# A change to a kernel

A Trainium2 kernel in raw Bass. Each change is traced through the code before it is run; then its result is given, and at the end why.

## The inputs

From the reference program:

~~~python
D_MODEL = 1024
BATCH = 1
SEQ = 1024
DEPTH = 2
GRID_W = 64
CTX_LEN = 256
MLA_HEADS = 8
MLA_NOPE = 64
MLA_ROPE = 32
MLA_V = 64
MLA_QK = MLA_NOPE + MLA_ROPE
MLA_WIDTH = MLA_HEADS * MLA_V
Q_RANK = 256
KV_RANK = 128
SC_WIDTH = 256
SC_K = 3
CF_WIDTH = 256
CF_K = 31
D_MIX = MLA_WIDTH + SC_WIDTH + CF_WIDTH
IN_SPLITS = (Q_RANK, KV_RANK, MLA_ROPE, MLA_WIDTH, SC_WIDTH, SC_WIDTH, SC_WIDTH, SC_WIDTH, 2 * CF_WIDTH, CF_WIDTH)
D_IN = Q_RANK + KV_RANK + MLA_ROPE + MLA_WIDTH + 4 * SC_WIDTH + 3 * CF_WIDTH
ROPE_THETA = 10000.0
Q_BLOCK = 128
EPS = 1e-6
LN_EPS = 1e-5
DEPTH_2 = 1
N_MOD = 6
ADA_SCALE = 0.5
DN_ALPHA = (2 * DEPTH_2) ** 0.25
DN_BETA = (8 * DEPTH_2) ** -0.25
SSD_HEADS = 8
SSD_HEAD_DIM = 64
SSD_INNER = SSD_HEADS * SSD_HEAD_DIM
SSD_GROUPS = 2
SSD_STATE = 128
SSD_CONV = 3
SSD_CHUNK = 128
SSD_XBC = SSD_INNER + 2 * SSD_GROUPS * SSD_STATE
RWKV_HEADS = 4
RWKV_HEAD_DIM = 64
RWKV_WIDTH = RWKV_HEADS * RWKV_HEAD_DIM
RWKV_DECAY_LORA = 64
GLA_HEADS = 4
def setup_inputs(seed=0):
    out = dict(first_inputs(seed))
    for name, value in second_inputs(seed + 1).items():
        if name != "x":
            out[name + "_2"] = value
    return out
def setup_inputs(seed=0):
    import zlib
    import numpy as np
    out = dict(_drawn_inputs(seed))
    spreads = {}
    factors = {'ctx': 3.96,
     'q_norm_w': 8.0,
     'kv_norm_w': 6.849,
     'q_head_norm_w': 8.0,
     'k_head_norm_w': 8.0,
     'cf_conv_b': 5.34,
     'cf_ln_w': 6.617,
     'cf_ln_b': 7.927,
     'cf_pw_b': 4.92,
     'ctx_2': 5.488,
     'c_ctx_2': 6.443,
     'ssd_conv_b_2': 23.3,
     'ssd_dt_bias_2': 81.76,
     'ssd_a_log_2': 2.678,
     'ssd_d_2': 38.528,
     'ssd_norm_w_2': 13.641,
     'rwkv_w2_2': 8.0,
     'rwkv_a0_2': 8.0,
     'rwkv_a2_2': 4.832,
     'rwkv_kk_2': 25.874,
     'rwkv_ka_2': 4.675,
     'rwkv_rk_2': 4.234,
     'rwkv_lnx_w_2': 36.89,
     'rwkv_lnx_b_2': 200.0,
     'gla_gu_2': 5.805,
     'gla_gb_2': 4.408,
     'gla_norm_w_2': 29.616,
     'ln2_b_2': 2.804}
    for name, (base, spread) in spreads.items():
        noise = np.random.default_rng([zlib.crc32(name.encode()), seed]).standard_normal(out[name].shape)
        drawn = base * np.exp(spread * noise) if base else spread * noise
        out[name] = jnp.asarray(drawn.astype(out[name].dtype))
    for name, factor in factors.items():
        out[name] = (out[name] * factor).astype(out[name].dtype)
    return out
~~~

## The kernel

This version passes the check below. Parts that the changes do not touch are left out, as marked.

~~~python
from contextlib import ExitStack, nullcontext
import numpy as np
import concourse.bass as bass
from concourse import mybir
F32 = mybir.dt.float32
U32 = mybir.dt.uint32
I32 = mybir.dt.int32
ALU = mybir.AluOpType
ACT = mybir.ActivationFunctionType
AX = mybir.AxisListType
P = 128
NCTX = 256
# ... lines 13 to 34 left out
def host_constants():
    parts, at, n = [], {}, 0
# ... lines 37 to 42 left out
        at[name] = (n, a.shape[1])
# ... lines 44 to 52 left out
    half = lambda m: np.concatenate([m[:64, :64], m[:64, :64]], 0)
# ... lines 54 to 56 left out
        same = (r // (2 * s)) == (c // (2 * s))
# ... lines 58 to 66 left out
    for name, C, scale in (("r", RCH, -np.exp(-0.5)), ("g", GCH, 1.0)):
# ... lines 68 to 72 left out
        put(name + "cf", scale * ((b & (r <= c)) * 1.0 - (b & lo)))
        put(name + "cb", scale * ((b & (r >= c)) * 1.0 - (b & hi)))
# ... lines 75 to 77 left out
        put(name + "sf", scale * np.concatenate([(inb & hi) * 1.0, (inb & lo) * 1.0], 1))
        put(name + "sb", scale * np.concatenate([(inb & lo) * 1.0, (inb & hi) * 1.0], 1))
# ... lines 80 to 99 left out
    at, n = {}, 0
    for name, a, l in COLUMNS:
        at[name] = n
# ... lines 103 to 115 left out
    def of(self, *scope):
        return Points(self, scope)
# ... lines 118 to 120 left out
    def hit(self, *name):
        c = self.count
        c.n += 1
        self.mine = c.n
        if name:
            c.known[self.scope + name] = c.n
        return c.sem
# ... lines 128 to 131 left out
    def at(self, *name):
        c = self.count
        return c.sem, (1 if c.dry else c.known[self.scope + name])
# ... lines 135 to 143 left out
    def hit(self, *name):
        i, r = self.n % len(self.sems), self.n // len(self.sems)
        self.n += 1
        self.known[name] = (i, 16 * (r + 1))
        return self.sems[i]
    def at(self, *name):
        i, v = (0, 16) if self.dry else self.known[name]
        return self.sems[i], v
# ... lines 152 to 194 left out
        ps = ctx.enter_context(nc.psum_tensor("banks", [P, 8 * 512], F32))
# ... lines 196 to 209 left out
def program(nc, A, B, out, ar, ps, sems, known, pe, dve, act, pool, sp):
# ... lines 211 to 230 left out
    def bank(b, n=512, p=P):
# ... lines 232 to 249 left out
    class modulation:
# ... lines 251 to 285 left out
        def tensor(self, e):
            S = self.a[0]
            Tn, Vn, Sn, Gn = points(S)
            acc, turned = bank(6), bank(7)
            q = 0
            e.wait_ge(*Sn.at("silu"))
            for r, nb in self.groups:
# ... lines 293 to 305 left out
                for j in range(4):
                    i = e.transpose(turned[:, P * j:P * j + P], self.row[:, P * j:P * j + P], ident)
                i.then_inc(Tn.hit("turned", r), 1)
                yield
            yield
        def vector(self, e):
            S, bias = self.a[0], self.a[2]
            Tn, Vn, Sn, Gn = points(S)
            acc, turned = bank(6), bank(7)
            e.memset(self.row, 0.0).then_inc(Vn.hit(), 1)
            for gi, (r, nb) in enumerate(self.groups):
# ... lines 317 to 321 left out
                    e.tensor_copy(self.row[32 * b:32 * b + 2, :], acc[32 * b:32 * b + 2, :]).then_inc(Vn.hit("row", r), 1)
                src = turned.rearrange("p (q b c) -> p b q c", q=4, b=4)[:, 0:nb, :, 0:2]
                e.wait_ge(*Tn.at("turned", r))
# ... lines 325 to 346 left out
        def __init__(self, sq, rs, mean, banks, opened=None, per_lane=0):
# ... lines 348 to 360 left out
    class normed:
        def __init__(self, S, src, dst, centre, eps, acol, scol, block, room, there, columns=lambda e: None, quick=False):
# ... lines 363 to 445 left out
        def scalar(self, e):
# ... lines 447 to 465 left out
            for k in range(KT):
                e.wait_ge(*Vn.at("scaled", k))
                e.activation(self.part(self.dst, k), self.part(self.dst, k), ACT.Identity, scale=self.acol(k, t0 < NCTX),
# ... lines 469 to 483 left out
                        self.tiles += [(wi, job, o, 0, w_, ti) for ti in job["tiles"]]
# ... lines 485 to 498 left out
    class project:
        def __init__(self, S, plan, src, norms, after, fine=None):
# ... lines 501 to 588 left out
        def scalar(self, e):
            S, plan = self.S, self.plan
            Tn, Vn, Sn, Gn = points(S)
            for n, (wi, jb, o, j, m, b) in enumerate(plan.tiles):
                f = ACT.Copy if jb["func"] is None else jb["func"]
# ... lines 594 to 630 left out
    class preparation:
# ... lines 632 to 788 left out
        def row_tensor(self, e, n):
# ... lines 790 to 806 left out
            e.wait_ge(*Vn.at("turned", n))
# ... lines 808 to 816 left out
        def row_scalar(self, e, n):
# ... lines 818 to 823 left out
            for g in range(2):
                e.wait_ge(*Tn.at("mm", n, g))
                src, q4 = self.mm[g].rearrange("p (h n) -> p h n", h=4), b["qt"][:, 4 * g:4 * g + 4, :]
                if kind == "q":
                    e.activation(q4, self.mm[g][:, 0:384].rearrange("p (h n) -> p h n", h=4), ACT.Copy).then_inc(Sn.hit("rows", n), 1)
                else:
                    e.activation(q4[:, :, 0:64], src[:, :, 0:64], ACT.Copy, scale=self.rkv[:, ti:ti + 1]).then_inc(Sn.hit(), 1)
                    if g == 0 and self.values_before(n) is not None:
                        e.wait_ge(*ld.at(self.S, "v", self.values_before(n)))
                    e.activation(b["v"][:, 256 * g:256 * g + 256].rearrange("p (h n) -> p h n", h=4), src[:, :, 64:128], ACT.Copy, scale=self.rkv[:, ti:ti + 1]).then_inc(Sn.hit("rows", n), 1)
# ... lines 834 to 850 left out
            for g in range(2):
                e.activation(b["out"][:, 4 * g:4 * g + 4, :], self.tr[g][0:QK, :].rearrange("p (h t) -> p h t", h=4), ACT.Copy, scale=self.scale_of[kind]).then_inc(Sn.hit("out", n), 1)
            yield
        def row_vector(self, e, n):
# ... lines 855 to 878 left out
            if ti >= 2:
# ... lines 880 to 885 left out
                e.tensor_tensor(x2, xc[:, :, 16:32], xs_[:, :, 0:16], ALU.add).then_inc(Vn.hit("turned", n), 1)
            else:
                e.wait_ge(*Vn.own())
                e.tensor_tensor(x, x, w32.unsqueeze(1).broadcast_to([P, HN, 32]), ALU.mult).then_inc(Vn.hit("turned", n), 1)
# ... lines 890 to 1052 left out
    class conv_end:
# ... lines 1054 to 1135 left out
        def scalar(self, e):
# ... lines 1137 to 1139 left out
            for si, (t0, n) in enumerate(self.segs):
# ... lines 1141 to 1147 left out
                for ft in range(2):
                    e.wait_ge(*Vn.at("scaled", si, ft))
                    e.activation(z[ft][:, t0:t0 + n], z[ft][:, t0:t0 + n], ACT.Silu, scale=col(f"clw{self.l}", ft),
# ... lines 1151 to 1167 left out
    def attention(l, last):
        S = f"att{l}"
        Tn, Vn, Sn, Gn = points(S)
        KTt = reg(WORK, 10240, 96).rearrange("p (h t) -> p h t", h=HN)
        V = reg(WORK + 10240, 5120).rearrange("p (j n) -> p j n", j=NT)
# ... lines 1173 to 1193 left out
        def before(n, q, step=1):
# ... lines 1195 to 1226 left out
        def core_tensor(e):
# ... lines 1228 to 1237 left out
            def turned(n, q, j0, jn):
# ... lines 1239 to 1265 left out
            for n in range(N):
# ... lines 1267 to 1270 left out
                for part in parts(n):
                    turned(n, *part)
# ... lines 1273 to 1318 left out
        def core_scalar(e):
            def copied(n, q, j0, jn):
# ... lines 1321 to 1323 left out
                e.activation(ptr[n % 4][:, P * j0:P * (j0 + jn)], bank(3 + q)[:, 0:P * jn], ACT.Copy).then_inc(Sn.hit("turn", n, q), 1)
            for n in range(N):
                c = mx[n % 8]
                e.wait_ge(*Vn.at("max", n))
                for q, j0, jn in parts(n):
                    if before(n, q, 2) is not None:
                        e.wait_ge(*Tn.at("turn", before(n, q, 2), q))
                    e.activation(pr[n % 2][:, P * j0:P * (j0 + jn)], bank(q)[:, 0:P * jn], ACT.Exp, bias=c[:, 3:4], scale=-1.0, accum_out=c[:, 4 + q:5 + q]).then_inc(Sn.hit("exp", n, q), 1)
# ... lines 1332 to 1338 left out
        class ended:
            def keys(self, e):
                e.wait_ge(*Tn.at("scores", N - 1, final))
            def turned(self, e):
# ... lines 1343 to 1366 left out
    class Slots:
        def __init__(self, banks):
            self.banks, self.uses = banks, []
        def give(self, *use, but=None):
            if but is not None and self.banks[len(self.uses) % len(self.banks)] is but:
                self.uses.append(None)
            self.uses.append(use)
        def of(self, *use):
            return self.banks[self.uses.index(use) % len(self.banks)]
        def free(self, e, Vn, Sn, *use):
            q = self.uses.index(use) - len(self.banks)
            if q >= 0 and self.uses[q] is None:
                q -= len(self.banks)
            if q >= 0:
                for c in (Vn, Sn):
                    if c.has("free", *self.uses[q]):
                        e.wait_ge(*c.at("free", *self.uses[q]))
    def mixers():
# ... lines 1385 to 1394 left out
        before = al.o
# ... lines 1396 to 1539 left out
        def prepare_scalar(e):
            Tn, Vn, Sn, Gn = points("prep")
            for ti in range(2):
                e.wait_ge(*Tn.at("xs", ti))
                e.activation(xs[:, ti, :], bank(ti % 2), ACT.Copy).then_inc(Sn.hit("xs", ti), 1)
# ... lines 1545 to 1550 left out
            for ti in range(2, NT):
                e.wait_ge(*Tn.at("xs", ti))
                e.activation(xs[:, ti, :], bank(ti % 2), ACT.Copy).then_inc(Sn.hit("xs", ti), 1)
# ... lines 1554 to 1617 left out
        class chunks32:
# ... lines 1619 to 1704 left out
            def scalar(self, e):
# ... lines 1706 to 1714 left out
                e.activation(b["k"], b["acs"], ACT.Exp, scale=-1.0).then_inc(Sn.hit("ek"), 1)
# ... lines 1716 to 1719 left out
                for c in range(4):
                    r = slice(32 * c, 32 * c + 32)
                    e.activation(b["kx"][r, P * c:P * c + P], b["k"][r, :], ACT.Copy).then_inc(Sn.hit("kx"), 1)
                if self.want:
# ... lines 1724 to 1726 left out
                    e.activation(b["kT"], self.A[:, 256:384], ACT.Copy).then_inc(Sn.hit(), 1)
                    for h in range(4):
                        r = slice(32 * h, 32 * h + 32)
                        e.activation(b["qx"][r, P * h:P * h + P], self.A[r, 128:256], ACT.Copy).then_inc(Sn.hit("qx"), 1)
                yield
        class inside:
# ... lines 1733 to 1794 left out
            def scalar(self, e):
                r, ti = self.r, self.ti
                Tn, Vn, Sn, Gn = points("inside", r)
                def wide(u):
# ... lines 1799 to 1803 left out
                    for h in range(4):
                        lac = 16 * ti + 8 * d + 4 * g + h
                        e.activation(lh[u % 2][:, P * h:P * h + P], masks[d][1], ACT.Copy, scale=la[:, lac:lac + 1]).then_inc(Sn.hit("lh", u), 1)
# ... lines 1807 to 1816 left out
        class ssd_end:
# ... lines 1818 to 1841 left out
            def scalar(self, e):
# ... lines 1843 to 1852 left out
                for g in range(2):
                    e.activation(b["y"][:, 256 * g:256 * g + 256], b["y"][:, 256 * g:256 * g + 256], ACT.Copy, scale=b["s"][:, g:g + 1]).then_inc(Sn.hit("y", r), 1)
# ... lines 1855 to 1858 left out
                for k in range(4):
                    e.activation(b["t"][:, P * k:P * k + P], bank(r % 2)[:, P * k:P * k + P], ACT.Copy, scale=col("ssd_norm_w", k)).then_inc(Sn.hit("out", r), 1)
# ... lines 1861 to 1873 left out
        class gla_end:
# ... lines 1875 to 1898 left out
            def scalar(self, e):
# ... lines 1900 to 1908 left out
                for k in range(2):
                    e.activation(b["t"][:, P * k:P * k + P], bank(4 + r % 2)[:, P * k:P * k + P], ACT.Copy, scale=col("gla_norm_w", k)).then_inc(Sn.hit("out", r), 1)
# ... lines 1911 to 1937 left out
        staged(*[(s, o.vector(dve)) for s, o in ends])
        staged(*[(s, o.scalar(act)) for s, o in ends])
        for r in range(8):
            store_turned(pool, "ends", r, 0, 4, end_of[r % 2]["t"])
            store_turned(pool, "gends", r, 768, 2, gend[r % 2]["t"])
        gate()
    def rwkv():
        al = Bump(0)
        RK = al(10240).rearrange("p (j n) -> p j n", j=NT)
        R, K, V, KK = (RK[:, :, 256 * i:256 * i + 256] for i in range(4))
        Y = al(2048).rearrange("p (j n) -> p j n", j=8)
        lo_ = [al(1280) for _ in range(3)]
        BS = al(40)
        rows = al(256 * 9)
        rb = [rows[:, 256 * i:256 * i + 256] for i in range(9)]
        w2, a2, g2 = al(256), al(256), al(256)
        mark = al.o
        mix = "rwkv"
        heads = lambda a: a.rearrange("p (g n) -> p g n", n=64)
        met = []
        for ti in (ti for step in zip(*order) for ti in step):
            if ti not in met:
                met.append(ti)
        def scan_sync(e):
            def load(dst, src, *name):
                ld.turn(e)
                e.dma_start(dst, src).then_inc(ld.hit(mix, *name), 16)
            srcs = [A["rwkv_w0_2"][0, 0], A["rwkv_a0_2"][0, 0], A["rwkv_w0_2"][0, 1], A["rwkv_a0_2"][0, 1], None, A["rwkv_ka_2"][0],
                    A["rwkv_rk_2"][0].rearrange("a b -> (a b)"), A["rwkv_lnx_w_2"][0], A["rwkv_lnx_b_2"][0]]
            parameter = lambda i: row_bcast(e, rb[i], srcs[i], mix, "row", i)
            tile = lambda ti: load(RK[:, ti, :], B["rk_d"][P * ti:P * ti + P, :], "tile", ti)
            for i, (nm, dst) in enumerate((("w2", w2), ("a2", a2))):
                load(lo_[i], B["lo_d"][P * i:P * i + P, :], "lo", i)
                load(dst, A[f"rwkv_{nm}_2"][0].rearrange("a k n -> (a k) n"), nm)
            parameter(0), parameter(1), parameter(5), tile(met[0])
            parameter(2), parameter(3), parameter(6), tile(met[1])
            for ti in met[2:]:
                tile(ti)
            load(lo_[2], B["lo_d"][256:384, :], "lo", 2)
            load(g2, A["rwkv_g2_2"][0], "g2")
            parameter(7), parameter(8)
        def there(e, n, *parameters):
            for i in parameters if n < 2 else ():
                e.wait_ge(*ld.at(mix, "row", i))
            step, d = items[n]
            if next(i for i, (s_, f) in enumerate(items) if order[f][s_] == order[d][step]) == n:
                e.wait_ge(*ld.at(mix, "tile", order[d][step]))
        al.o = mark
        z3 = lambda a: a.rearrange("p (g v) -> p g v", g=2)
        h64 = lambda a: a.rearrange("p (h n) -> p h n", n=64)
        both4 = lambda nm: cm(nm).unsqueeze(1).broadcast_to([P, 4, 64])
        LEVELS = (2, 4, 8, 16, 32)
        PERIOD, LONG = 7, 18
        half = [slice(0, 64), slice(64, 128)]
        items = [(step, d) for step in range(NT) for d in range(2)]
        wanted = lambda step, d: order[d][step] >= 2
        class lane:
            def __init__(self, i):
                self.la2, self.kd, self.bb, self.acs, self.ep, self.em, self.ex = (al(n) for n in (512, 256, 256, 256, 256, 256, 256))
                self.sg, self.aa = self.la2[:, 0:256], self.la2[:, 256:512]
                self.al_, self.be, self.ka, self.rh = (al(256) for _ in range(4))
                self.tr = al(1024)
                self.aT, self.bT, self.kT, self.rT = (self.tr[:, 256 * j:256 * j + 256].rearrange("p (g t) -> p g t", g=2) for j in range(4))
                self.AB, self.BQ = al(512), al(768)
                self.AN = self.AB[:, 256:512]
                self.BT, self.QK_, self.QB = (self.BQ[:, 256 * j:256 * j + 256] for j in range(3))
                self.TTN, self.XX = al(512), al(256)
                self.TT_, self.TN = self.TTN[:, 0:256], self.TTN[:, 256:512]
                self.am = [al(256), al(256)]
                self.WT, self.X1, self.UB, self.q1 = (al(256) for _ in range(4))
                self.WTv = z3(self.WT)
                self.gs, self.sc = al(8), al(4)
                self.gsv = self.gs.rearrange("p (g c) -> p g c", g=2)
                self.sl = Slots([bank(2 * i), bank(2 * i + 1)])
                for n in range(i, len(items), 3):
                    give = self.sl.give
                    give("lo", n), give("cum", n), give("tr", n, 0), give("tr", n, 1)
                    for q in range(2):
                        give("gram", n, q, 0), give("gram", n, q, 1)
                    for s_ in LEVELS:
                        give("x", n, s_), give("tt", n, s_)
                        if s_ == 2:
                            give("x1", n)
                    give("wt", n, 0), give("wt", n, 1), give("ub", n)
        lanes = [lane(i) for i in range(3)]
        def grams(b, want):
            return [((b.bT, b.aT), (b.aT, b.bT)), ((b.kT, b.aT), (b.kT, b.rT), (b.bT, b.rT)) if want else ((b.kT, b.aT),)]
        def pre_tensor(e, n):
            Tn, Vn, Sn, Gn = points("rwkv_scan")
            step, d = items[n]
            b, f, hp, ti, want = lanes[n % 3], d == 0, half[d], order[d][step], wanted(step, d)
            sl, tok, v = b.sl, slice(P * ti, P * ti + P), V[:, ti, :]
            o = sl.of("lo", n)
            sl.free(e, Vn, Sn, "lo", n)
            if n == 0:
                for name in (("lo", 0), ("lo", 1), ("w2",), ("a2",)):
                    e.wait_ge(*ld.at(mix, *name))
            op = e.matmul(o[:, 0:256], lo_[0][hp, tok], w2[hp, :], start=True, stop=True)
            op = e.matmul(o[:, 256:512], lo_[1][hp, tok], a2[hp, :], start=True, stop=True)
            op.then_inc(Tn.hit("lo", n), 1)
            yield
            yield
            o = sl.of("cum", n)
            sl.free(e, Vn, Sn, "cum", n)
            e.wait_ge(*Sn.at("sig", n))
            op = e.matmul(o[:, 0:256], cm("rcf" if f else "rcb"), b.sg, start=True, stop=True)
            for g in range(2):
                op = e.matmul(o[:, 256 + 4 * g:260 + 4 * g], b.sg[:, P * g:P * g + P], cm("rsf" if f else "rsb"), start=True, stop=True)
            op.then_inc(Tn.hit("cum", n), 1)
            yield
            yield
            for q, pair in enumerate(((b.al_, b.be), (b.ka, b.rh) if want else (b.ka,))):
                o = sl.of("tr", n, q)
                sl.free(e, Vn, Sn, "tr", n, q)
                e.wait_ge(*Vn.at("tr", n, q))
                for i_, src in enumerate(pair):
                    for g in range(2):
                        op = e.transpose(o[:, 256 * i_ + P * g:256 * i_ + P * g + P], src[:, P * g:P * g + P], ident)
                op.then_inc(Tn.hit("tr", n, q), 1)
            yield
            for gi, grp in enumerate(grams(b, want)):
                e.wait_ge(*Sn.at("free", "tr", n, gi))
                for pa in range(2):
                    sl.free(e, Vn, Sn, "gram", n, gi, pa)
                for q, (lhs, rhs) in enumerate(grp):
                    for g in range(2):
                        for c in range(2):
                            for pa in range(2):
                                o = P * q + 64 * g
                                op = e.matmul(sl.of("gram", n, gi, pa)[half[c], o:o + 64], lhs[half[pa], g, half[c]], rhs[half[pa], g, half[c]], start=True, stop=True)
                op.then_inc(Tn.hit("gram", n, gi), 1)
                yield
            for li, s_ in enumerate(LEVELS):
                o = sl.of("x", n, s_)
                sl.free(e, Vn, Sn, "x", n, s_)
                AM = b.am[li % 2]
                e.wait_ge(*Vn.at("tt", n, li))
                e.wait_ge(*Gn.at("am", n, li))
                for h in range(4):
                    hs_ = slice(64 * h, 64 * h + 64)
                    for tp in half:
                        op = e.matmul(o[tp, hs_], AM[tp, hs_], b.TT_[tp, hs_], start=True, stop=True)
                op.then_inc(Tn.hit("x", n, li), 1)
                yield
                o = sl.of("tt", n, s_)
                sl.free(e, Vn, Sn, "tt", n, s_)
                e.wait_ge(*Sn.at("free", "x", n, s_))
                for lhs, rhs, c0 in ((b.TN, b.XX, 0), (b.XX, b.TN, 256))[0:2 if s_ < 32 else 1]:
                    for h in range(4):
                        hs_ = slice(64 * h, 64 * h + 64)
                        for tp in half:
                            op = e.matmul(o[tp, c0 + 64 * h:c0 + 64 * h + 64], lhs[tp, hs_], rhs[tp, hs_], start=True, stop=True)
                op.then_inc(Tn.hit("tt", n, s_), 1)
                if s_ == 2:
                    o = sl.of("x1", n)
                    sl.free(e, Vn, Sn, "x1", n)
                    there(e, n)
                    e.wait_ge(*Vn.at("free", "gram", n, 1, 1))
                    for h in range(4):
                        hs_ = slice(64 * h, 64 * h + 64)
                        for tp in half:
                            op = e.matmul(o[tp, hs_], b.BT[tp, hs_], v[tp, hs_], start=True, stop=True)
                    op.then_inc(Tn.hit("x1", n), 1)
                yield
            e.wait_ge(*Vn.at("tt", n, 5))
            for c in range(2):
                sl.free(e, Vn, Sn, "wt", n, c)
            for h in range(4):
                for c, tp in enumerate(half):
                    hs_ = slice(64 * h, 64 * h + 64)
# ... lines 2108 to 2119 stand in the diff
            Tn, Vn, Sn, Gn = points("rwkv_scan")
            step, d = items[n]
            b, f, ti, want = lanes[n % 3], d == 0, order[d][step], wanted(step, d)
            sl, r, k, kk = b.sl, R[:, ti, :], K[:, ti, :], KK[:, ti, :]
            there(e, n, *((0, 1, 5) if f else (2, 3)))
            e.wait_ge(*Tn.at("lo", n))
            if n >= 3 and wanted(*items[n - 3]):
                e.wait_ge(*Gn.at("q1", n - 3))
            e.tensor_tensor(b.la2, sl.of("lo", n), rows[:, 512 * d:512 * d + 512], ALU.add).then_inc(Vn.hit("free", "lo", n), 1)
            yield
            yield
            e.wait_ge(*Sn.at("sig", n))
            e.scalar_tensor_tensor(b.kd, b.aa, 1.0, rb[5], ALU.subtract, ALU.mult).then_inc(Vn.hit(), 1)
            e.tensor_tensor(b.bb, kk, b.aa, ALU.mult).then_inc(Vn.hit(), 1)
            e.wait_ge(*Vn.own())
            e.scalar_tensor_tensor(b.kd, b.kd, 1.0, k, ALU.add, ALU.mult).then_inc(Vn.hit("kd", n), 1)
            e.wait_ge(*Sn.at("gs", n))
            e.scalar_tensor_tensor(b.acs, b.sg, float(np.exp(-0.5)), sl.of("cum", n)[:, 0:256], ALU.mult, ALU.add).then_inc(Vn.hit("free", "cum", n), 1)
            yield
            if n >= 3:
                e.wait_ge(*Vn.at("chain_end", n - 3))
            e.wait_ge(*Sn.at("ex", n))
            e.tensor_tensor(b.al_, kk, b.ex, ALU.mult).then_inc(Vn.hit(), 1)
            e.tensor_tensor(b.be, b.bb, b.em, ALU.mult).then_inc(Vn.hit("tr", n, 0), 1)
            e.tensor_tensor(b.ka, b.kd, b.em, ALU.mult).then_inc(Vn.hit("tr", n, 1), 1)
            if want:
                e.tensor_tensor(b.rh, r, b.ep, ALU.mult).then_inc(Vn.hit("tr", n, 1), 1)
            yield
            if want:
                e.wait_ge(*Gn.at("q1", n))
                e.tensor_reduce(b.sc, h4(b.q1), AX.X, ALU.add).then_inc(Vn.hit("bonus", n), 1)
                e.wait_ge(*Vn.own())
                e.tensor_tensor(BS[:, 4 * ti:4 * ti + 4], BS[:, 4 * ti:4 * ti + 4], b.sc, ALU.add).then_inc(Vn.hit(), 1)
            yield
            for gi, grp in enumerate(grams(b, want)):
                w_ = len(grp)
                dst = (b.AB, b.BQ)[gi][:, 0:256 * w_].rearrange("p (q g two n) -> p two q g n", q=w_, g=2, two=2)
                o_, nc_ = cat[("rm", "rpf" if f else "rpb")[gi]]
                o_ = CONST + o_ + (64 if gi == 0 and not f else 0)
                msk = ar[:, o_:o_ + 64 * w_].rearrange("p (q n) -> p q n", q=w_).unsqueeze(2).broadcast_to([P, w_, 2, 64])
                e.wait_ge(*Tn.at("gram", n, gi))
                for pa in range(2):
                    e.tensor_tensor(dst[:, pa], sl.of("gram", n, gi, pa)[:, 0:P * w_].rearrange("p (q g n) -> p q g n", q=w_, g=2), msk, ALU.mult).then_inc(Vn.hit("free", "gram", n, gi, pa), 1)
                if gi == 0:
                    o_ = CONST + cat["lv1"][0] + (0 if f else 64)
                    lv = ar[:, o_:o_ + 128].rearrange("p (q n) -> p q n", q=2).unsqueeze(2).broadcast_to([P, 2, 4, 64])
                    e.wait_ge(*Vn.own())
                    e.tensor_tensor(b.TTN.rearrange("p (q h n) -> p q h n", q=2, h=4), b.AB.rearrange("p (q h n) -> p q h n", q=2, h=4), lv, ALU.mult).then_inc(Vn.hit(), 1)
                    e.wait_ge(*Vn.own())
                    e.tensor_tensor(h64(b.TTN), cm("id64").unsqueeze(1).broadcast_to([P, 8, 64]), h64(b.TTN), ALU.subtract).then_inc(Vn.hit("tt", n, 0), 1)
                yield
            for li, s_ in enumerate(LEVELS):
                yield
                w_ = 512 if s_ < 32 else 256
                e.wait_ge(*Tn.at("tt", n, s_))
                e.tensor_tensor(b.TTN[:, 0:w_], b.TTN[:, 0:w_], sl.of("tt", n, s_)[:, 0:w_], ALU.subtract).then_inc(Vn.hit("free", "tt", n, s_), 1)
                Vn.note("tt", n, li + 1)
                yield
            yield
        def pre_scalar(e, n):
            Tn, Vn, Sn, Gn = points("rwkv_scan")
            step, d = items[n]
            b, ti, want = lanes[n % 3], order[d][step], wanted(step, d)
            sl = b.sl
            e.wait_ge(*Vn.at("free", "lo", n))
            e.activation(b.la2, b.la2, ACT.Sigmoid).then_inc(Sn.hit("sig", n), 1)
            yield
            yield
            e.wait_ge(*Tn.at("cum", n))
            if n >= 3:
                e.wait_ge(*Vn.at("scaled", n - 3))
            e.activation(b.ep, sl.of("cum", n)[:, 0:256], ACT.Exp).then_inc(Sn.hit(), 1)
            e.activation(b.em, sl.of("cum", n)[:, 0:256], ACT.Exp, scale=-1.0).then_inc(Sn.hit(), 1)
            e.activation(b.gs, sl.of("cum", n)[:, 256:264], ACT.Exp).then_inc(Sn.hit("gs", n), 1)
            e.wait_ge(*Vn.at("free", "cum", n))
            e.activation(b.ex, b.acs, ACT.Exp).then_inc(Sn.hit("ex", n), 1)
            yield
            yield
            if n >= 3:
                e.wait_ge(*Tn.at("end", n - 3))
            for q in range(2):
                w_ = 512 if want or q == 0 else 256
                e.wait_ge(*Tn.at("tr", n, q))
                e.activation(b.tr[:, 512 * q:512 * q + w_], sl.of("tr", n, q)[:, 0:w_], ACT.Copy).then_inc(Sn.hit("free", "tr", n, q), 1)
            yield
            yield
            yield
            for li, s_ in enumerate(LEVELS):
                e.wait_ge(*Tn.at("x", n, li))
                e.activation(b.XX, sl.of("x", n, s_)[:, 0:256], ACT.Copy).then_inc(Sn.hit("free", "x", n, s_), 1)
                yield
                if s_ == 2:
                    e.wait_ge(*Tn.at("x1", n))
                    e.activation(b.X1, sl.of("x1", n)[:, 0:256], ACT.Copy).then_inc(Sn.hit("free", "x1", n), 1)
                yield
            e.wait_ge(*Tn.at("wt", n))
# ... lines 2216 to 2222 stand in the diff
            step, d = items[n]
            b, f, ti, want = lanes[n % 3], d == 0, order[d][step], wanted(step, d)
            def masked(li):
                if li >= 2:
                    e.wait_ge(*Tn.at("x", n, li - 2))
                e.tensor_tensor(h64(b.am[li % 2]), h64(b.AN), both4(("lvl" if f else "lvu") + str(LEVELS[li])), ALU.mult).then_inc(Gn.hit("am", n, li), 1)
            yield
            yield
            there(e, n, 6)
            e.wait_ge(*Vn.at("kd", n))
            if want:
                if n >= 3 and wanted(*items[n - 3]):
                    e.wait_ge(*Vn.at("bonus", n - 3))
                e.tensor_tensor(b.q1, R[:, ti, :], b.kd, ALU.mult).then_inc(Gn.hit(), 1)
                e.wait_ge(*Gn.own())
                e.tensor_tensor(b.q1, b.q1, rb[6], ALU.mult).then_inc(Gn.hit("q1", n), 1)
            yield
            yield
            yield
            e.wait_ge(*Vn.at("free", "gram", n, 0, 1))
            masked(0)
            yield
            masked(1)
            yield
            for li, s_ in enumerate(LEVELS):
                yield
                if li < 3:
                    masked(li + 2)
                yield
            yield
        class chain:
            def __init__(self, d):
                self.zeros = al(768)
                self.Z, self.zt = self.zeros[:, 0:256], [self.zeros[:, 256:512], self.zeros[:, 512:768]]
                self.U = al(256)
                self.bank = bank(6 + d)
                self.chunks = (0, 1) if d == 0 else (1, 0)
        chains = [chain(0), chain(1)]
        last_chunk = lambda step, ci: step == NT - 1 and ci == 1
        def chain_tensor(e, n):
            Tn, Vn, Sn, Gn = points("rwkv_scan")
            step, d = items[n]
            b, s, ti, want = lanes[n % 3], chains[d], order[d][step], wanted(step, d)
            v, o = V[:, ti, :], s.bank
            yield
            for ci, c in enumerate(s.chunks):
                tp = half[c]
                e.wait_ge(*Sn.at("free", "wt", n, 1))
                e.wait_ge(*Vn.at("zt", n, ci))
                if n >= 2:
                    e.wait_ge(*Vn.at("chain_end", n - 2))
                for g in range(2):
                    op = e.matmul(o[tp, P * g:P * g + P], b.WTv[:, g, tp], z3(s.zt[ci])[:, g, :], start=True, stop=True)
                op.then_inc(Tn.hit("u", n, ci), 1)
                yield
                e.wait_ge(*Vn.at("u", n, ci))
                if not last_chunk(step, ci):
                    for g in range(2):
                        for first, (lhs, rhs) in enumerate(((b.ka, v), (b.be, s.U))):
                            for pa in range(2):
                                h = 2 * g + pa
                                hs_ = slice(64 * h, 64 * h + 64)
                                op = e.matmul(o[half[pa], 256 + 64 * g:320 + 64 * g], lhs[tp, hs_], rhs[tp, hs_], start=not first, stop=bool(first))
                    op.then_inc(Tn.hit("dz", n, ci), 1)
                yield
            if want:
                e.wait_ge(*Vn.at("scaled", n))
                for g in range(2):
                    for cj, c in enumerate(s.chunks):
                        op = e.matmul(o[half[c], P * g:P * g + P], b.rT[:, g, half[c]], z3(s.zt[cj])[:, g, :], start=True, stop=False)
                    for h in (2 * g, 2 * g + 1):
                        hs_ = slice(64 * h, 64 * h + 64)
                        for lhs, rhs in ((b.QK_, v), (b.QB, s.U)):
                            for tp in half:
                                op = e.matmul(o[tp, hs_], lhs[tp, hs_], rhs[tp, hs_], start=False, stop=lhs is b.QB and h % 2 == 1)
                op.then_inc(Tn.hit("end", n), 1)
            else:
                Tn.note("end", n)
            yield
        def chain_vector(e, n):
            Tn, Vn, Sn, Gn = points("rwkv_scan")
            step, d = items[n]
            b, s, ti, want = lanes[n % 3], chains[d], order[d][step], wanted(step, d)
            there = 2 * order[1 - d].index(ti) + 1 - d
            def scaled(ci):
                c = s.chunks[ci]
                e.wait_ge(*Vn.own())
                e.tensor_tensor(z3(s.zt[ci]), z3(s.Z), b.gsv[:, :, 2 + c:3 + c].broadcast_to([P, 2, P]), ALU.mult).then_inc(Vn.hit("zt", n, ci), 1)
            e.wait_ge(*Sn.at("gs", n))
            if n >= 2:
                e.wait_ge(*Vn.at("chain_end", n - 2))
            scaled(0)
            yield
            for ci, c in enumerate(s.chunks):
                tp = half[c]
                e.wait_ge(*Tn.at("u", n, ci))
                e.wait_ge(*Sn.at("free", "ub", n))
                e.tensor_tensor(s.U[tp, :], s.bank[tp, 0:256], b.UB[tp, :], ALU.add).then_inc(Vn.hit("u", n, ci), 1)
                yield
                if not last_chunk(step, ci):
                    e.wait_ge(*Tn.at("dz", n, ci))
                    for pa in range(2):
                        pr_ = half[pa]
                        e.tensor_tensor(z3(s.Z)[pr_, :, pr_], z3(s.zt[ci])[pr_, :, pr_], s.bank[pr_, 256:384].rearrange("p (g v) -> p g v", g=2), ALU.add).then_inc(Vn.hit(), 1)
                    e.wait_ge(*Vn.own())
                    e.tensor_tensor(z3(s.Z), z3(s.Z), b.gsv[:, :, c:c + 1].broadcast_to([P, 2, P]), ALU.mult).then_inc(Vn.hit("chain_end", n), 1)
                if ci == 0:
                    scaled(1)
                Vn.note("scaled", n)
                yield
            if want:
                e.wait_ge(*Tn.at("end", n))
                if there < n:
                    e.wait_ge(*Vn.at("chain_end", there))
                e.tensor_tensor(Y[:, ti - 2, :], Y[:, ti - 2, :], s.bank[:, 0:256], ALU.add).then_inc(Vn.hit("chain_end", n), 1)
            yield
        def stages(pre, then=None):
            lanes_ = [(PERIOD * n, pre(n)) for n in range(len(items))]
            return lanes_ + [(PERIOD * n + LONG, then(n)) for n in range(len(items))] if then else lanes_
        def clear(e):
            Tn, Vn, Sn, Gn = points("rwkv_scan")
            for s in chains:
                e.memset(s.zeros, 0.0).then_inc(Vn.hit(), 1)
            e.memset(BS, 0.0).then_inc(Vn.hit(), 1)
            e.memset(Y, 0.0).then_inc(Vn.hit(), 1)
            e.wait_ge(*Vn.own())
        scan_sync(sp)
        clear(dve)
        staged(*stages(lambda n: pre_tensor(pe, n), lambda n: chain_tensor(pe, n)))
        staged(*stages(lambda n: pre_vector(dve, n), lambda n: chain_vector(dve, n)))
        staged(*stages(lambda n: pre_scalar(act, n)))
        staged(*stages(lambda n: pre_gpsimd(pool, n)))
        gate()
        al.o = mark
        t1, t2, sq = ([al(1024), al(1024)] for _ in range(3))
        ybuf = [al(1024), al(1024)]
        mean, root = [al(16), al(16)], [al(16), al(16)]
        gates = [ps[:, 0:1024], ps[:, 1024:2048]]
        columns = [ps[:, 2048:3072], ps[:, 3072:4096]]
        flat = lambda a: a.rearrange("p j n -> p (j n)")
        each = lambda a: a.unsqueeze(2).broadcast_to([P, 16, 64])
        row4 = lambda a: a.unsqueeze(1).broadcast_to([P, 4, 256])
        by4 = lambda a: a.rearrange("p (j n) -> p j n", j=4)
        end = "rwkv_end"
        def end_vector(e):
            Tn, Vn, Sn, Gn = points(end)
            for i in range(2):
                y = heads(flat(Y[:, 4 * i:4 * i + 4, :]))
                e.tensor_reduce(mean[i], y, AX.X, ALU.add).then_inc(Vn.hit(), 1)
                e.wait_ge(*Vn.own())
                e.tensor_scalar(mean[i], mean[i], 1.0 / 64, None, ALU.mult).then_inc(Vn.hit(), 1)
                e.wait_ge(*Vn.own())
                e.tensor_tensor(heads(t1[i]), y, each(mean[i]), ALU.subtract).then_inc(Vn.hit("sub", i), 1)
            for i in range(2):
                v, bonus = V[:, 4 * i + 2:4 * i + 6, :].rearrange("p j (h n) -> p j h n", n=64), BS[:, 16 * i + 8:16 * i + 24].rearrange("p (j h) -> p j h", j=4)
                e.wait_ge(*Sn.at("sq", i))
                e.tensor_reduce(root[i], heads(sq[i]), AX.X, ALU.add).then_inc(Vn.hit(), 1)
                e.wait_ge(*Vn.own())
                e.tensor_scalar(root[i], root[i], 1.0 / 64, 64e-5, ALU.mult, ALU.add).then_inc(Vn.hit("var", i), 1)
                e.tensor_tensor(t2[i].rearrange("p (j h n) -> p j h n", j=4, n=64), v, bonus.unsqueeze(3).broadcast_to([P, 4, 4, 64]), ALU.mult).then_inc(Vn.hit(), 1)
                e.wait_ge(*Vn.own())
                e.tensor_tensor(by4(t2[i]), by4(t2[i]), row4(rb[8]), ALU.add).then_inc(Vn.hit(), 1)
                e.wait_ge(*Sn.at("root", i))
                e.reciprocal(root[i], root[i]).then_inc(Vn.hit(), 1)
                e.wait_ge(*Vn.own())
                e.tensor_tensor(heads(t1[i]), heads(t1[i]), each(root[i]), ALU.mult).then_inc(Vn.hit(), 1)
                e.wait_ge(*Vn.own())
                e.tensor_tensor(by4(t1[i]), by4(t1[i]), row4(rb[7]), ALU.mult).then_inc(Vn.hit(), 1)
                e.wait_ge(*Vn.own())
                e.tensor_tensor(t1[i], t1[i], t2[i], ALU.add).then_inc(Vn.hit(), 1)
                e.wait_ge(*Tn.at("gate", i))
                e.wait_ge(*Vn.own())
                e.tensor_tensor(t1[i], t1[i], gates[i], ALU.mult).then_inc(Vn.hit("y", i), 1)
        def end_scalar(e):
            Tn, Vn, Sn, Gn = points(end)
            for i in range(2):
                e.wait_ge(*Vn.at("sub", i))
                e.activation(sq[i], t1[i], ACT.Square).then_inc(Sn.hit("sq", i), 1)
            for i in range(2):
                e.wait_ge(*Vn.at("var", i))
                e.activation(root[i], root[i], ACT.Sqrt).then_inc(Sn.hit("root", i), 1)
            for i in range(2):
                for k in range(2):
                    e.wait_ge(*Tn.at("out", i, k))
                    e.activation(ybuf[i][:, 512 * k:512 * k + 512], columns[i][:, 512 * k:512 * k + 512], ACT.Copy).then_inc(Sn.hit("out", i, k), 1)
# ... lines 2408 to 2431 left out
    def moe_sparse(m2):
# ... lines 2433 to 2466 left out
        both = ps[:, 512:1536]
# ... lines 2468 to 2480 left out
        def route_sync(e):
# ... lines 2482 to 2492 left out
            for q in range(9):
                if q < 8:
                    e.wait_ge(*SC.of("shared").at("turned", turn_at["H", q]))
# ... lines 2496 to 2562 left out
            e.tensor_copy(g2r, both).then_inc(Vn.hit("row"), 1)
# ... lines 2564 to 2717 left out
        def shared_tensor(e):
            Tn, Vn, Sn, Gn = points("shared")
            def turn_rows(kind, ti):
                n = turn_at[kind, ti]
                if n:
                    e.wait_ge(*Sn.at("turned", n - 1))
# ... lines 2724 to 2727 left out
                op.then_inc(Tn.hit("turned", n), 1)
# ... lines 2729 to 2758 left out
        def shared_scalar(e):
            Tn, Vn, Sn, Gn = points("shared")
            def rows_out(kind, ti):
                n = turn_at[kind, ti]
                e.wait_ge(*Tn.at("turned", n))
# ... lines 2764 to 2767 left out
                e.activation((stg if kind == "H" else xst)[ti % 2], both, ACT.Copy, scale=1.0 if kind == "H" else ALPHA).then_inc(Sn.hit("turned", n), 1)
            for q in range(9):
# ... lines 2770 to 2775 left out
                if q:
# ... lines 2777 to 2780 left out
                    e.activation(shT[p % 2], HBK[:, 0:256], ACT.Copy).then_inc(Sn.hit("hT", p), 1)
                    rows_out("X", p)
                yield
        def shared_vector(e):
            Tn, Vn, Sn, Gn = points("shared")
            for q in range(9):
# ... lines 2787 to 2791 left out
                if q:
# ... lines 2793 to 2798 left out
                    e.wait_ge(*Sn.at("turned", turn_at["X", p]))
# ... lines 2800 to 2813 left out
        class blocks:
# ... lines 2815 to 2938 left out
            def scalar(self, e):
                S, q0, q1 = self.S, self.q0, self.q1
                Tn, Vn, Sn, Gn = self.points()
                def turn_x(q):
# ... lines 2943 to 2945 left out
                    e.activation(xT[(q - q0) % 2][:, 512:1024], XBK[:, 512:1024], ACT.Copy).then_inc(Sn.hit("xT", q), 1)
                def turn_h(q):
# ... lines 2948 to 2950 left out
                    e.activation(hT[(q - q0) % 2], HBK[:, 0:256], ACT.Copy).then_inc(Sn.hit("hT", q), 1)
# ... lines 2952 to 2968 left out
        more = lambda e: e.If(e.value_load(nt[0:1, :].bitcast(I32), min_val=0, max_val=NE) > 0)
# ... lines 2970 to 3085 left out
        for g, at, of in ((0, 0, 8), (2, 8, 32)):
# ... lines 3087 to 3089 left out
    class mixing:
# ... lines 3091 to 3107 left out
        def turned(self, n):
            return self.ORDER[n] < 6
        def place(self, n):
            return sum(self.turned(i) for i in range(n))
        def emptied(self, e, n):
            if self.turned(n):
                e.wait_ge(*TC.of("in2").at("turned", n))
# ... lines 3115 to 3164 left out
        def row_tensor(self, e, n):
            Tn, Vn, Sn, Gn = points("in2")
            e.wait_ge(*Vn.at("mix", n))
            for q, (t0, w_) in enumerate(self.groups):
# ... lines 3169 to 3174 left out
                Tn.note("turned", n)
                yield
        def strip_scalar(self, e, n):
# ... lines 3178 to 3186 left out
            e.activation(o[:, 0:NCTX], a[:, CO:CO + NCTX], ACT.Copy, scale=self.own[:, i:i + 1]).then_inc(Sn.hit(), 1)
            e.activation(o[:, NCTX:T], a[:, XO:XO + NX], ACT.Copy, scale=self.own[:, 9 + i:10 + i]).then_inc(Sn.hit("own", n), 1)
            for _ in range(3):
                yield
            if not self.turned(n):
# ... lines 3192 to 3198 left out
            for q, (t0, w_) in enumerate(self.groups):
# ... lines 3200 to 3205 left out
                e.activation(rows[:, t0:t0 + w_, :], bank(6 + u % 2)[:, 0:P * w_].rearrange("p (j n) -> p j n", j=w_), ACT.Copy).then_inc(Sn.hit("group", u), 1)
# ... lines 3207 to 3222 left out
        def strip_sync(self, e, n):
# ... lines 3224 to 3226 left out
            if self.turned(n):
# ... lines 3228 to 3243 left out
        def tensor_lanes(self, e):
            return [(at + 3, self.row_tensor(e, n)) for n, at in enumerate(self.starts) if self.turned(n)]
# ... lines 3246 to 3256 left out
        columns = lambda e: e.wait_ge(*VC.of("mod2").at("done", 0))
# ... lines 3258 to 3391 left out
~~~

## The check

Each version is built for the chip and then run in the instruction-level simulator with its race detector on. The run must end, and the outputs must be finite and agree with the reference within bounds. A version can fail by a data race, a semaphore race, a deadlock, NaN or inf, wrong values, a read of memory that it has not written, or a refusal by the build. The simulator fills memory that was never written with NaN and refuses most reads of bytes that still belong to an earlier tile.

## Change 1, to the kernel above

~~~diff
--- before.py
+++ after.py
@@ -2108,12 +2108,11 @@
                     op = e.matmul(sl.of("wt", n, c)[half[h % 2], 64 * (h // 2):64 * (h // 2) + 64], b.al_[tp, hs_], b.TT_[tp, hs_], start=True, stop=True)
             op.then_inc(Tn.hit("wt", n), 1)
             o = sl.of("ub", n)
-            sl.free(e, Vn, Sn, "ub", n)
             e.wait_ge(*Sn.at("free", "x1", n))
             for h in range(4):
                 hs_ = slice(64 * h, 64 * h + 64)
                 for tp in half:
-                    op = e.matmul(o[tp, hs_], b.TT_[tp, hs_], b.X1[tp, hs_], start=True, stop=True)
+                    op = e.matmul(o[tp, 256 + 64 * h:320 + 64 * h], b.TT_[tp, hs_], b.X1[tp, hs_], start=True, stop=True)
             op.then_inc(Tn.hit("ub", n), 1)
             yield
         def pre_vector(e, n):
@@ -2216,7 +2215,7 @@
             for c, tp in enumerate(half):
                 e.activation(b.WTv[:, :, tp], sl.of("wt", n, c)[:, 0:P].rearrange("p (g t) -> p g t", g=2), ACT.Copy, scale=-1.0).then_inc(Sn.hit("free", "wt", n, c), 1)
             e.wait_ge(*Tn.at("ub", n))
-            e.activation(b.UB, sl.of("ub", n)[:, 0:256], ACT.Copy, scale=-1.0).then_inc(Sn.hit("free", "ub", n), 1)
+            e.activation(b.UB, sl.of("ub", n)[:, 256:512], ACT.Copy, scale=-1.0).then_inc(Sn.hit("free", "ub", n), 1)
             yield
         def pre_gpsimd(e, n):
             Tn, Vn, Sn, Gn = points("rwkv_scan")
~~~

### Trace

1. Hunk a, `pre_tensor`: removes `sl.free(e, Vn, Sn, "ub", n)` and moves the ub matmul output from columns 0:256 to 256:512 of `sl.of("ub", n)`. Hunk b, `pre_scalar`: the read into `b.UB` moves from columns 0:256 to 256:512 of that bank. Objects touched: PSUM banks of `lanes[n % 3]`, count "ub", and the Sn name ("free", "wt", n, 0), no longer waited on here.

2. Slot numbers. Each item gives lo 0, cum 1, tr 2 and 3, gram 4 to 7, x2 8, tt2 9, x1 10, x4 11, tt4 12, x8 13, tt8 14, x16 15, tt16 16, x32 17, tt32 18, wt0 19, wt1 20, ub 21. That makes 22 uses, an even count, so parity is the same for every item. Lane 0 has banks 0 and 1: wt0 is in bank 1, wt1 in bank 0, ub in bank 1. Items 0, 3 and the last of the lane are alike; lanes 1 and 2 use banks 2/3 and 4/5.

3. What did the removed call wait for? For ub, q = 21 - 2 = 19, which is wt0. `c.has("free", "wt", n, 0)` matches the Sn count, hit by the first `e.activation(b.WTv[:, :, tp], sl.of("wt", n, c)[:, 0:P]...)`. The old code therefore held the ub matmuls until ScalarE had finished reading wt0.

4. Do bytes overlap now? wt0 occupies columns 0:128 of bank 1 (64 * (h // 2) up to 128). ub occupies `256 + 64 * h : 320 + 64 * h`, which is 256:512 for h = 0..3. The bytes are disjoint, and 512 fp32 columns is exactly the 2 KiB bank, so the access is legal and in bounds. The reader uses 256:512, 256 columns for the 256 of `b.UB`. Values match.

5. Could an older reader still hold columns 256:512 of bank 1? The last full-width use there is tt2 (index 9), read by VectorE. x4 at index 11 waited for ("free", "tt", n, 2), and PE issues in order after that. The lower-column x reads are covered by the frees up to x32, which wt0 waited for. Closed.

6. Do start flags hurt? Each ub matmul has `start=True`, clearing written-bits over bank 1 in its quadrants. The Trainium skill's PSUM page says only bits are cleared, not data, and wt0 is never accumulated onto later. wt0 data survives; no value fault.

7. Does anything else keep the ub matmuls behind the wt0 read? The remaining wait is `Sn.at("free", "x1", n)`, hit at s_ == 2, long before wt. The `Vn.at("tt", n, 5)` wait comes before the wt matmuls. No yield lies between wt and ub, and a yield would not be a wait in any case. After `op.then_inc(Tn.hit("wt", n), 1)` PE streams 8 ub matmuls into bank 1. The same increment releases ScalarE at `e.wait_ge(*Tn.at("wt", n))`, and its first activation reads bank 1, partitions 0:128. Nothing orders the two streams.

8. Is the same bank with disjoint columns enough? The Trainium skill's PSUM page says a TensorE write and a ScalarE read in one bank and 32-partition quadrant collide whatever the columns, and must be guarded by bank. ub writes both `half` ranges, hence all four quadrants, and the wt0 read spans all four. This is a bank conflict for n = 0 and for every later item. The printed kernel keeps such orders elsewhere: VectorE reads cum only after `Sn.at("gs", n)`, once ScalarE's reads of that bank are done.

9. A second question: PE against itself. wt0 matmuls contract over rows 0:64 and write partitions `half[h % 2]` of bank 1, including 64:128. ub with tp = 64:128 contracts over rows 64:128 and writes partitions 64:128 of bank 1. Those are different row tiles on one bank and quadrant. The same page says queue order is not enough between row tiles. The removed wait also separated these. This is a second unordered conflict of the same class.

10. Later uses. The next lane item's lo (22) waits for wt1 and cum (23) waits for ("free", "ub", n), whose Sn count comes after the wt0 hit, so its bank is quiet. `chain_vector` still waits for ("free", "ub", n) before reading `b.UB`. No increment is lost, so all count values stand and no deadlock or semaphore race appears.

11. Weighing: values, bounds and counts hold. The unordered ScalarE read and PE write in one bank occur for each item, with the row-tile conflict beside them. The forecast is a failure by the race detector as a PSUM bank conflict, first met at n = 0.

Verdict before the run: it fails with a data race (chance of passing: 7 in 100).

### Result

The version failed with a data race.

~~~text
PsumBankConflict: PSUM bank conflict (core 0): PE WRITE(banks) and the earlier PE WRITE(banks) both use PSUM bank 1, partitions 64-95, and nothing orders them: the earlier instruction is PE instruction #7604 and engine PE is only synchronized with PE instructions through #7586. PSUM collision: two Tensor Engine matmuls from different row tiles (stationary operands at SBUF partitions 0 and 64, tiling mode 64x64) write the same PSUM bank quadrant (partitions 64-127 and 64-127) without ordering. The PE array runs different row tiles of one tiling mode concurrently; on trn2 this is NRT error 1004 (PSUM_COLLISION) at 4 or more fp32 columns per matmul and silently wrong sums at 1-2 columns.
Prior Instruction I-21301 :  PE Matmult out=[dt.float32@banks_set+262720:[[4096, 64], [1, 64]]] in=[dt.float32@arena_set+24808:[[52900, 64], [1, 64]], dt.float32@arena_set+21480:[[52900, 64], [1, 64]]] start_tensor_calc=True stop_tensor_calc=True tile_size=(64, 64) tile_position=(0, 64) 
Current Instruction I-21305 :  PE Matmult out=[dt.float32@banks_set+262912:[[4096, 64], [1, 64]]] in=[dt.float32@arena_set+3411752:[[52900, 64], [1, 64]], dt.float32@arena_set+3410216:[[52900, 64], [1, 64]]] start_tensor_calc=True stop_tensor_calc=True tile_size=(64, 64) tile_position=(64, 64) 
~~~

## Why change 1 failed

Another version passed the same check. Against the failing version (the hunks that bear on the fault; 3 others are left out):

~~~diff
--- before.py
+++ after.py
@@ -2107,12 +2107,11 @@
                     hs_ = slice(64 * h, 64 * h + 64)
                     op = e.matmul(sl.of("wt", n, c)[half[h % 2], 64 * (h // 2):64 * (h // 2) + 64], b.al_[tp, hs_], b.TT_[tp, hs_], start=True, stop=True)
             op.then_inc(Tn.hit("wt", n), 1)
-            o = sl.of("ub", n)
             e.wait_ge(*Sn.at("free", "x1", n))
             for h in range(4):
                 hs_ = slice(64 * h, 64 * h + 64)
-                for tp in half:
-                    op = e.matmul(o[tp, 256 + 64 * h:320 + 64 * h], b.TT_[tp, hs_], b.X1[tp, hs_], start=True, stop=True)
+                for c, tp in enumerate(half):
+                    op = e.matmul(sl.of("wt", n, c)[tp, 256 + 64 * h:320 + 64 * h], b.TT_[tp, hs_], b.X1[tp, hs_], start=True, stop=True)
             op.then_inc(Tn.hit("ub", n), 1)
             yield
         def pre_vector(e, n):
@@ -2211,11 +2210,11 @@
                     e.wait_ge(*Tn.at("x1", n))
                     e.activation(b.X1, sl.of("x1", n)[:, 0:256], ACT.Copy).then_inc(Sn.hit("free", "x1", n), 1)
                 yield
-            e.wait_ge(*Tn.at("wt", n))
+            e.wait_ge(*Tn.at("ub", n))
             for c, tp in enumerate(half):
-                e.activation(b.WTv[:, :, tp], sl.of("wt", n, c)[:, 0:P].rearrange("p (g t) -> p g t", g=2), ACT.Copy, scale=-1.0).then_inc(Sn.hit("free", "wt", n, c), 1)
-            e.wait_ge(*Tn.at("ub", n))
-            e.activation(b.UB, sl.of("ub", n)[:, 256:512], ACT.Copy, scale=-1.0).then_inc(Sn.hit("free", "ub", n), 1)
+                e.activation(b.WTv[:, :, tp], sl.of("wt", n, c)[:, 0:P].rearrange("p (g t) -> p g t", g=2), ACT.Copy, scale=-1.0).then_inc(Sn.hit("turned", n, c), 1)
+            for c, tp in enumerate(half):
+                e.activation(b.UB[tp, :], sl.of("wt", n, c)[tp, 256:512], ACT.Copy, scale=-1.0).then_inc(Sn.hit("free", "wt", n, c), 1)
             yield
         def pre_gpsimd(e, n):
             Tn, Vn, Sn, Gn = points("rwkv_scan")
~~~

For lane 0, `sl.of("wt", n, 0)` and `sl.of("ub", n)` are both bank 1 (slots 19 and 21 over two banks). A wt matmul with c = 0 has its stationary operand at partitions 0:64 and, for odd h, writes partitions 64:128. A ub matmul with the second `tp` has it at 64:128 and also writes 64:128.

The offsets fit. 262720 is partition 64, bank 1, column 64 (wt, h = 3, c = 0). 262912 is the same partition and bank, column 256 (ub, h = 0). The message names the pair; that n is 0 is likely.

The removed `sl.free(e, Vn, Sn, "ub", n)` waited for ScalarE's read of wt slot 0, which itself waited for all wt matmuls, so it had ordered the two row tiles. Disjoint columns do not help. The rule, from the PSUM page and the message: different row tiles of one tiling mode may not write one bank quadrant unordered, and queue order is not enough.

The repair's `sl.of("wt", n, c)[tp, 256 + 64 * h:320 + 64 * h]` gives each bank one row tile, so this cures the fault. A chip would be harmed: at 64 columns per matmul, error 1004.

The trace in hindsight. The forecast was right. Step 9 found the reported pair exactly: wt0 on rows 0:64 and ub on rows 64:128, both into partitions 64:128 of bank 1. Step 11 led with the ScalarE read against the PE write from step 8 and set the row tiles beside it; the message reports the row tiles. The ScalarE pair is equally unordered in the printed lines, but not run. The passing version has neither: `e.wait_ge(*Tn.at("ub", n))` now precedes the reads of wt, and each bank serves one row tile. The slot count of 22 and the parities in step 2 recount correctly, and bank 1 in the message agrees. Steps 2 and 3 use `bank` and `c.has`, whose bodies are left out; the bank in the message agrees with the first, and the meaning of the second is read from its name and use.

To carry over. When a change drops a wait between two matmul groups that share a PSUM bank, list for each matmul its row tile (stationary start partition) and its output quadrants, as well as the engines reading that bank; disjoint columns do not separate them.
